# A change to a kernel

A Trainium2 kernel in raw Bass. Each change is traced through the code before it is run; then its result is given, and at the end why.

## The inputs

From the reference program:

~~~python
D_MODEL = 1024
BATCH = 1
SEQ = 256
DEPTH = 1
HG_HEADS = 4
HG_DK = 128
HG_DV = 128
HG_KEY_WIDTH = HG_HEADS * HG_DK
HG_WIDTH = HG_HEADS * HG_DV
HG_CHUNK = 64
MB_HEADS = 8
MB_DH = 64
MB_WIDTH = MB_HEADS * MB_DH
MB_BLOCK = 256
MB_TOPK = 3
MB_QCHUNK = 16
REL_BUCKETS = 32
REL_MAX_DIST = 128
N_GROUPS = 4
EXPERTS_PER_GROUP = 8
N_EXPERTS = N_GROUPS * EXPERTS_PER_GROUP
TOP_K = 2
EXPERT_HIDDEN = 512
MOE_BLOCK = 128
DN_ALPHA = (2.0 * DEPTH) ** 0.25
DN_BETA = (8.0 * DEPTH) ** -0.25
NORM_EPS = 1e-5
IN_SIZES = (HG_KEY_WIDTH, HG_KEY_WIDTH, HG_WIDTH, HG_WIDTH, MB_WIDTH, MB_WIDTH, MB_WIDTH, D_MODEL, D_MODEL)
IN_COLS = sum(IN_SIZES)
DEPTH_2 = 2
FOX_HEADS = 8
FOX_HEAD_DIM = 64
DIFF_HEADS = 4
DIFF_HEAD_DIM = 64
DIFF_V_DIM = 2 * DIFF_HEAD_DIM
FOX_WIDTH = FOX_HEADS * FOX_HEAD_DIM
DIFF_WIDTH = DIFF_HEADS * DIFF_V_DIM
MIX_WIDTH = FOX_WIDTH + DIFF_WIDTH
D_FF = 2816
Q_BLOCK = 128
ROPE_THETA = 10000.0
FFN_RES_WEIGHT = 0.5
IN_COLS_2 = int(sum(IN_SPLITS))
def setup_inputs(seed=0):
    out = dict(first_inputs(seed))
    for name, value in second_inputs(seed + 1).items():
        if name != "x":
            out[name + "_2"] = value
    return out
def setup_inputs(seed=0):
    import zlib
    import numpy as np
    out = dict(_drawn_inputs(seed))
    spreads = {}
    factors = {'lb_logits': 3.875,
     'hg_norm_g': 2.798,
     'rel_bias': 3.114,
     'b_group': 4.058,
     'b_expert': 4.35,
     'ffn1_norm_2': 4.287,
     'lambda_q1_2': 4.528,
     'diff_subln_2': 17.005,
     'ffn2_norm_2': 5.815,
     'final_norm_2': 7.493,
     'mix_norm_2': 2.973,
     'lambda_q2_2': 3.714,
     'lambda_k2_2': 3.305}
    for name, (base, spread) in spreads.items():
        noise = np.random.default_rng([zlib.crc32(name.encode()), seed]).standard_normal(out[name].shape)
        drawn = base * np.exp(spread * noise) if base else spread * noise
        out[name] = __import__('jax').numpy.asarray(drawn.astype(out[name].dtype))
    for name, factor in factors.items():
        out[name] = (out[name] * factor).astype(out[name].dtype)
    return out
~~~

## The kernel

This version passes the check below. Parts that the changes do not touch are left out, as marked.

~~~python
import math
from contextlib import ExitStack
import numpy as np
import concourse.bass as bass
from concourse import mybir
F32 = mybir.dt.float32
F32R = mybir.dt.float32r
I32 = mybir.dt.int32
ALU = mybir.AluOpType
ACT = mybir.ActivationFunctionType
AX = mybir.AxisListType
P = 128
T = 256
TT = T // P
D = 1024
KB = D // P
# ... lines 17 to 19 left out
MB_HEADS = 8
DH = 64
BUCKETS = 32
# ... lines 23 to 25 left out
EXPERTS = GROUPS * PER_GROUP
ROUTED = GROUPS + EXPERTS
TOP_K = 2
LAYERS = 2
D_FF = 2816
# ... lines 31 to 34 left out
PER_SLOT = 24
SLOT = PER_SLOT * P
RING = 8
# ... lines 38 to 41 left out
V_SLOTS = 4
T_BLOCKS = 36
FIRST_SLOTS = 16 + 6
EXPERT_SLOTS = 4
MOE_SLOTS = EXPERTS * EXPERT_SLOTS
MIX_AT = CHUNKS
# ... lines 48 to 54 stand in the diff
LAYER_UNITS = 12
# ... lines 56 to 62 stand in the diff
LAYER_PARAMS = {"ffn1": 8, "mix": 8, "ffn2": 8, "subln": 1, "lam": 4}
ROWS = {"b_router": ROUTED, "forget": LAYERS * 8}
def offsets(widths):
    at, out = 0, {}
# ... lines 67 to 80 left out
class Chain:
# ... lines 82 to 87 left out
    def mark(self, instruction):
        instruction.then_inc(self.sem, 1)
        self.n += 1
    def wait(self):
        self.eng.wait_ge(self.sem, self.n)
# ... lines 93 to 97 left out
def program(nc, x_in, first_w, moe_w, layer_w, consts_in, late_in, iota_in, params_in, rows_in, b_v_in, out):
    ctx = ExitStack()
    with ctx:
        def sb(name, shape, dt=F32):
            return ctx.enter_context(nc.sbuf_tensor(name, shape, dt))
        def overlaid(name, shape, before, parts, after):
            with nc.sbuf_tensor(name, shape, F32) as first:
# ... lines 105 to 111 left out
        def S(name):
            if name not in sems:
                sems[name] = ctx.enter_context(nc.semaphore(name))
            return sems[name]
# ... lines 116 to 124 left out
        ring, w_hi, w_lo = overlaid("ring", [P, RING, SLOT], 2 * SLOT,
                                    {"w_hi": (2, SLOT), "w_lo": (2, SLOT)}, 2 * SLOT)
        x_t = sb("x_t", [P, KB, T])
        h_t = sb("h_t", [P, KB, T])
        sq = sb("sq", [P, KB, T])
        stat = sb("stat", [P, 4, T])
        vtok = sb("vtok", [P, TT, D])
# ... lines 132 to 138 stand in the diff
        ffs = sb("ffs", [P, 6, TT, 8])
        band = sb("band", [P, 8, SUB])
        decays = sb("decays", [P, 2, 4 * NSUB])
        AREA = 14336
        SPLIT = 2 * (KB + 2) * T
        area, h_hi, h_lo, hid_hi, hid_lo = overlaid(
            "area", [P, AREA], AREA - SPLIT,
            {"h_hi": (KB, T), "h_lo": (KB, T), "hid_hi": (2, T), "hid_lo": (2, T)}, 0)
        def carve(sizes, limit=AREA):
            at, got = 0, {}
            for name, shape in sizes.items():
                n = math.prod(shape)
                v = area[:, at:at + n]
                if len(shape) > 1:
                    names = "abcd"[:len(shape)]
                    v = v.rearrange(f"p ({' '.join(names)}) -> p {' '.join(names)}", **dict(zip(names, shape)))
                got[name] = v
                at += n
            assert at <= limit, at
            return got
# ... lines 159 to 162 left out
        b_v = gates[0:1, 0:4, :].rearrange("p a t -> p (a t)")
        band_p = probs[:, :, :, :].rearrange("p (r c) j t -> p r (c j) t", r=2)
        kdec = sq[:, :, :].rearrange("p (r h) t -> p r h t", r=2)
# ... lines 166 to 179 stand in the diff
                       "hid": (2, T), "late": (late_n,)}, AREA - SPLIT)
        qk, od, ncum, rotated = three["qk"], three["od"], three["ncum"], three["rot"]
        scratch = nc.dram_tensor("bias_rows_dram", [8, 2 * T], F32, kind="Internal").ap()
        copies = nc.dram_tensor("bias_copies_dram", [P, MB_HEADS * 2 * T], F32, kind="Internal").ap()
        ps = [ctx.enter_context(nc.psum_tensor(f"bank{i}", [P, 512], F32)) for i in range(8)]
        ring_full = [S(f"ring_full{i}") for i in range(RING)]
        def const(name, parts=P):
            at, n = c_at[name]
            return consts[0:parts, at:at + n]
# ... lines 189 to 200 left out
        def halves(bank):
            return ps[bank][:, :].rearrange("p (a t) -> p a t", a=2)
        def settled(eng):
            eng.sem_inc(S("waits_passed"), 1)
        layer_full = [S(f"layer_full{i}") for i in range(len(RAW))]
        ones, ident = const("ones"), const("ident")
        block = ctx.enter_context(nc.Block())
        @block.sync
        def _(sp):
            def fill(n, src):
                sp.dma_start(ring[:, n % RING, :], src).then_inc(ring_full[n % RING], 16)
            def slot_of(w, at):
                return w[bass.ds(at, 1)].rearrange("a p n -> (a p) n")
            sp.dma_start(x_t[:], x_in).then_inc(S("x_loaded"), 16)
            for n in range(FIRST_SLOTS + 2 * EXPERT_SLOTS):
                if n == 1:
                    sp.dma_start(params[:], params_in).then_inc(S("params_loaded"), 16)
                    sp.dma_start(rows[:], rows_in).then_inc(S("rows_loaded"), 16)
                    sp.dma_start(b_v, b_v_in).then_inc(S("b_v_loaded"), 16)
                    sp.dma_start(consts[:], consts_in).then_inc(S("consts_loaded"), 16)
                if n >= RING and n < FIRST_SLOTS + RING - LAG:
                    sp.wait_ge(S("slot_used"), n - RING + LAG + 1)
                elif n >= RING:
                    sp.wait_ge(S("logits_done"), 1)
                fill(n, first_w[n] if n < FIRST_SLOTS else moe_w[n - FIRST_SLOTS])
# ... lines 226 to 239 stand in the diff
            for i, place in enumerate(RAW):
                sp.dma_start(ring[:, place, :], layer_w[i]).then_inc(layer_full[i], 16)
            with sp.Fori(0, LAYERS * LAYER_SLOTS // len(RAW) - 1) as g:
                for i, place in enumerate(RAW):
                    sp.wait_ge(S("lo_ready"), 2 * len(RAW) * g + 2 * i + 2)
                    sp.dma_start(ring[:, place, :], slot_of(layer_w, len(RAW) * (g + 1) + i))\
                        .then_inc(layer_full[i], 16)
            sp.wait_ge(S("h_made"), KB * (3 * LAYERS + 1))
            sp.dma_start(out, h_t[:]).then_inc(S("stored"), 16)
            sp.wait_ge(S("stored"), 16)
        @block.gpsimd
        def _(pool):
# ... lines 252 to 258 left out
            rows_of = MB_HEADS * 2 * T
# ... lines 260 to 264 left out
            def attention(kind, s0, o0):
                scores, outs = attention_units(kind)
                ends = [last for last, _ in outs]
                for s, (what, c) in enumerate(scores):
# ... lines 269 to 275 left out
                    elif c % 2 == 0:
                        own.mark(n)
                    else:
                        own(n)
                        a, b = probs[:, s % 4, :, :], probs[:, (s - 1) % 4, :, :]
                        pool.tensor_tensor(a, a, b, ALU.add).then_inc(S("probs_ready"), 1)
# ... lines 282 to 288 stand in the diff
            with pool.Fori(0, LAYERS) as layer:
                def norm_lo(norm):
                    for b in range(KB):
                        pool.wait_ge(S("h_hi_ready"), 3 * KB * layer + KB * (norm - 1) + b + 1)
                        settled(pool)
# ... lines 294 to 306 left out
        def _(pe):
            def arrived(n, more=0):
                pe.wait_ge(ring_full[n % RING], 16 * (n // RING + 1) + 16 * more)
                return n % RING
# ... lines 311 to 319 left out
            def half(bank, i, parts=P):
                return ps[bank][0:parts, i * T:(i + 1) * T]
            def column_sums(bank, src, told, n):
                for b in range(KB):
                    if b % 2 == 0:
                        pe.wait_ge(S(told), PAIRS * (n - 1) + b // 2 + 1)
# ... lines 326 to 379 left out
            def out_product(n0, first, src):
                for j in range(KB):
# ... lines 382 to 384 left out
                    if j % 2:
                        last.then_inc(S("wide_done"), 1)
# ... lines 387 to 407 left out
            for u, (what, b) in enumerate(projection_units()):
# ... lines 409 to 415 left out
                if what == "t":
                    for side in range(2):
                        first = (b + side) * KB + (V_SLOTS * PER_SLOT if b >= 12 else 0)
# ... lines 419 to 480 left out
            assigned = routing[:, 0:TT * EXPERTS].rearrange("p (j e) -> p j e", j=TT)
            strict = const("tri_strict")
            pe.matmul(ps[3][:, 0:EXPERTS], strict, assigned[:, 0, :], start=True, stop=True)
            pe.matmul(ps[3][:, EXPERTS:2 * EXPERTS], ones, assigned[:, 0, :], start=True, stop=False)
            pe.matmul(ps[3][:, EXPERTS:2 * EXPERTS], strict, assigned[:, 1, :], start=False, stop=True)
            pe.matmul(ps[3][0:EXPERTS, P:2 * P], assigned[:, 0, :], ones, start=True, stop=False)
            pe.matmul(ps[3][0:EXPERTS, P:2 * P], assigned[:, 1, :], ones, start=False, stop=True)\
# ... lines 488 to 564 stand in the diff
                column_sums(0, sq, "sq_ready", 2 + value)
            def product(out_ap, a_hi, a_lo, b_hi, b_lo, start, stop, **flags):
                first = pe.matmul(out_ap, a_hi, b_hi, start=start, stop=False, **flags)
                pe.matmul(out_ap, a_hi, b_lo, start=False, stop=False, **flags)
                return first, pe.matmul(out_ap, a_lo, b_hi, start=False, stop=stop, **flags)
# ... lines 570 to 572 left out
            with pe.Fori(0, LAYERS) as layer:
# ... lines 574 to 585 left out
                def swiglu(at, f, norm):
                    def gate_up(c, g=0):
# ... lines 588 to 590 left out
                        for side, k in sorted(order, key=lambda n: n[1]) if c == 0 else order:
                            if c == 0 and side == 0:
                                norm_block(norm, k)
                            m0, m = weight_product(half(c % 4, side), at + c, (side * KB + k) * P, h_hi[:, k, :],
                                                   h_lo[:, k, :], start=side == k == 0, stop=k == KB - 1,
                                                   skip_group_check=True)
# ... lines 597 to 599 left out
                    def down(c, g=0, first=False, last=False):
                        part_ready(at + c, "B", g)
                        pe.wait_ge(S("hid_made"), 2 * CHUNKS * layer + f * CHUNKS + c + 5 + 8 * g)
                        for j in range(KB):
# ... lines 604 to 606 left out
                            if last and j % 2:
                                m.then_inc(S("wide_done"), 1)
# ... lines 609 to 624 left out
                for u in range(LAYER_UNITS):
                    if u >= 4:
                        pe.wait_ge(S("proj_read"), FIRST_UNITS + LAYER_UNITS * layer + u - 3)
                    if u < V_SLOTS:
                        part_ready(MIX_AT + u, "A")
                        side = (MIX_AT + u) % 2
                        for j in range(TT):
                            tokens = slice(j * P, (j + 1) * P)
# ... lines 633 to 704 left out
        def _(act):
            own = Chain(act, S("act_own"))
            def root(name, value, out_ap, in_ap, told):
                act.wait_ge(S(name), value)
                act.activation(out_ap, in_ap, ACT.Sqrt).then_inc(S(told), 1)
            def squares(waited, value):
                for p in range(PAIRS):
                    act.wait_ge(S(waited), PAIRS * (value - 1) + p + 1)
                    settled(act)
                    pair = slice(2 * p, 2 * p + 2)
                    act.activation(sq[:, pair, :], x_t[:, pair, :], ACT.Square).then_inc(S("sq_ready"), 1)
            def layer_norm(n, b, told):
                squares("centred", n)
                root("var_ready", n, stat[:, 2, :], stat[:, 1, :], "std_ready")
                for k in range(KB):
                    act.wait_ge(S("scaled"), KB * (n - 1) + k + 1)
                    m = act.activation(x_t[:, k, :], x_t[:, k, :], ACT.Identity, bias=param(b, k))
                    if k % 2:
                        m.then_inc(S(told), 1)
            def attention(kind, s0, o0, extra=None):
                scores, outs = attention_units(kind)
                for s in range(len(scores) + COPY):
# ... lines 727 to 733 left out
                    for o, (end, _) in enumerate(outs):
                        if end == s - COPY:
# ... lines 736 to 738 left out
                            act.copy(probs_t[:, o % 2, :, :], halves(2 + o % 2)).then_inc(S("turned_copied"), 1)
# ... lines 740 to 742 left out
            act.activation(lbs[:, 4:12], lbs[:, 4:12], ACT.Exp).then_inc(S("lb_exp"), 1)
# ... lines 744 to 779 left out
            second = routing[:, 960:960 + TT]
            act.activation(second, second, ACT.Exp).then_inc(S("second_exp"), 1)
            act.wait_ge(S("x_tok_done"), 1)
            for j in range(TT):
# ... lines 784 to 807 stand in the diff
                if first_slot_of is not None:
                    hi_part(first_slot_of, 0, "A")
                root("var_ready", 2 + value, stat[:, 2, :], stat[:, 1, :], "std_ready")
                for b in range(KB if split else 0):
                    act.wait_ge(S("h_made"), KB * (value - 1) + b + 1)
                    settled(act)
                    act.copy(h_hi[:, b, :], h_t[:, b, :]).then_inc(S("h_hi_ready"), 1)
            def hi_part(layer, q, part, more=0, counts=1):
                lo, hi = (0, PART_A * P) if part == "A" else (PART_A * P, SLOT)
                if part == "A":
                    act.wait_ge(layer_full[q % 4], 16 * (LAYER_SLOTS // 4) * layer + 16 * (q // 4 + 1) + 4 * more)
                settled(act)
                act.copy(w_hi[:, q % 2, lo:hi], ring[:, RAW[q % 4], lo:hi]).then_inc(S("hi_ready"), counts)
            def split_step(layer, q, more=0):
                act.wait_ge(S("a_begun"), LAYER_SLOTS * layer + q + 1 + more)
# ... lines 823 to 827 left out
            def swiglu(layer, f):
                at = FFN2_AT * f
                def gate(c, more):
# ... lines 831 to 833 left out
                    act.activation(three["sg"][:, c % 2, :], ps[c % 4][:, 0:T], ACT.Silu).then_inc(S("silu_done"), 1)
# ... lines 835 to 839 left out
            with act.Fori(0, LAYERS) as layer:
# ... lines 841 to 861 left out
                act.activation(lams[:, 2:4], ps[4][:, 256:258], ACT.Exp).then_inc(S("lam_exp"), 1)
# ... lines 863 to 869 left out
                def mixed_hi(waited, value, lo, hi):
                    act.wait_ge(S(waited), value)
                    settled(act)
                    act.copy(h_hi[:, lo:hi, :], h_t[:, lo:hi, :]).then_inc(S("mix_hi_ready"), 1)
# ... lines 874 to 887 left out
        def _(dve):
            own = Chain(dve, S("dve_own"))
            tt, ts, stt = dve.tensor_tensor, dve.tensor_scalar, dve.scalar_tensor_tensor
            def over(a, n, where=1):
                v = a.unsqueeze(where)
                return v.to_broadcast([*v.shape[:where], n, *v.shape[where + 1:]])
            def attention(kind, s0, o0, extra=None):
                scores, outs = attention_units(kind)
                def scores_in(s):
# ... lines 897 to 902 left out
                    for j in range(TT):
                        add = bias[:, h, P * (1 - j):P * (1 - j) + T] if what == "m" else \
# ... lines 905 to 972 left out
            def layer_norm(n, g):
# ... lines 974 to 976 left out
                for p in range(PAIRS):
                    pair = x_t[:, 2 * p:2 * p + 2, :]
# ... lines 979 to 990 left out
            tt(lbs[:, 8:12], l1, lbs[:, 0:4], ALU.subtract).then_inc(S("lb_shifted"), 1)
# ... lines 992 to 997 left out
            ts(lbs[:, 20:24], param("b_in", 12, 4), DH ** -0.5, None, ALU.mult).then_inc(S("lb_ready"), 1)
# ... lines 999 to 1059 left out
            flat = stat[:, :, :].rearrange("p a t -> p (a t)").rearrange("p (h j t) -> p h j t", h=4, j=TT)
# ... lines 1061 to 1078 left out
            own.wait()
            for j in range(KB):
                dve.wait_ge(S("ab_done"), j + 1)
                own(tt(sq[:, j, :], ps[j % 4][:, 0:T], gates[:, j, :], ALU.mult))
                own(tt(stat[:, j % 2, :], ps[j % 4][:, T:2 * T], gates[:, KB + j, :], ALU.mult))
                tt(sq[:, j, :], sq[:, j, :], stat[:, j % 2, :], ALU.add).then_inc(S("mixed_ready"), 1)
            residual(1, ALPHA, 1.0)
            layer_norm(1, "ln1_g")
# ... lines 1087 to 1098 stand in the diff
                own(tt(key, key, over(rev, TT), ALU.mult))
                own(dve.tensor_reduce(rank, key, AX.X, ALU.max))
                own(tt(where, key, over(rank, values.shape[2], 2), ALU.is_equal))
            dve.wait_ge(S("logits_done"), 1)
# ... lines 1103 to 1105 left out
            tt(shifted, lg, over(gmax, GROUPS, 2), ALU.subtract).then_inc(S("group_shifted"), 1)
# ... lines 1107 to 1116 left out
            tt(second, top2, top1, ALU.subtract).then_inc(S("second_shifted"), 1)
            first_of(masked, top2, const("rev_expert"), keyed, e2)
            tt(assigned, e1, e2, ALU.add).then_inc(S("assigned_ready"), 1)
# ... lines 1120 to 1122 left out
            dve.wait_ge(S("second_exp"), 1)
            own(ts(den, second, 1.0, None, ALU.add))
            own(dve.reciprocal(den, den))
            own(tt(w1, pgrp, den, ALU.mult))
# ... lines 1127 to 1185 stand in the diff
            dve.wait_ge(S("late_loaded"), 16)
            def swiglu(layer, f):
                at = FFN2_AT * f
                def hidden(c, more):
                    n = 2 * CHUNKS * layer + CHUNKS * f + c + more
                    hid = three["hid"][:, c % 2, :]
# ... lines 1192 to 1194 left out
                    tt(hid, three["sg"][:, c % 2, :], ps[c % 4][:, T:2 * T], ALU.mult).then_inc(S("hid_whole"), 1)
                    dve.wait_ge(S("hid_whole"), n + 1)
                    settled(dve)
                    dve.tensor_copy(hid_hi[:, c % 2, :], hid).then_inc(S("hid_hi_made"), 1)
# ... lines 1199 to 1207 left out
            with dve.Fori(0, LAYERS) as layer:
                own.mark(dve.tensor_copy(cur[:, 0:l_n], params[:, bass.ds(p_at["layers"][0] + l_n * layer, l_n)]))
                own(dve.tensor_copy(cur[:, l_n:l_n + 2], consts[:, bass.ds(c_at["lam_init"][0] + 2 * layer, 2)]))
# ... lines 1211 to 1223 left out
                stt(ffs[:, 1, :, :], z, -1.0, z, ALU.mult, ALU.min).then_inc(S("forget_shifted"), 1)
                split_step(layer, MIX_AT + 1)
                dve.wait_ge(S("forget_log"), layer + 1)
                stt(ffs[:, 5, :, :], z, 0.0, ffs[:, 4, :, :], ALU.min, ALU.subtract).then_inc(S("log_f_ready"), 1)
                def rope(r):
                    dve.wait_ge(S("rotated"), 4 * layer + r + 1)
                    pair = qk[:, 2 * r:2 * r + 2, :]
# ... lines 1231 to 1233 left out
                    tt(pair, pair, turned, ALU.add).then_inc(S("rope_done"), 1)
# ... lines 1235 to 1240 left out
                ts(ncum[0:8, :], ps[5][0:8, 0:T], -1.0, None, ALU.mult).then_inc(S("ncum_ready"), 1)
# ... lines 1242 to 1267 left out
                own.wait()
# ... lines 1269 to 1278 left out
def constant_tables():
# ... lines 1280 to 1282 left out
    half = BUCKETS // 2
# ... lines 1284 to 1295 left out
    init = [0.8 - 0.6 * math.exp(-0.3 * n) for n in range(LAYERS)]
    tables = {
        "ident": np.eye(P), "ones": np.ones((P, P)), "tri": idx[:, None] <= idx[None, :],
        "tri_strict": idx[:, None] < idx[None, :], "rot": rot, "band": band.reshape(P, -1),
        "blk": (idx // SUB)[:, None] == np.arange(P // SUB)[None, :],
# ... lines 1301 to 1306 stand in the diff
    angle = np.concatenate([t.astype(np.float32)[:, None] * inv[None, :]] * 2, axis=1)
# ... lines 1308 to 1314 stand in the diff
    k, n = w.shape
    return w.reshape(k // P, P, n // P, P).transpose(1, 2, 0, 3)
def flat(*parts):
    return np.concatenate([p.reshape(P, -1) for p in parts], axis=1)
def slots(a, n):
    full = np.zeros((P, n * SLOT), np.float32)
    full[:, :a.shape[1]] = a
    return full.reshape(P, n, SLOT).transpose(1, 0, 2)
# ... lines 1323 to 1331 left out
def layouts(i):
    w, b = i["w_in"][0], i["b_in"][0]
    at = {}
    first = 0
    for name, n in (("q", 512), ("f", 512), ("v", 512), ("g", 512), ("mq", 512), ("mk", 512), ("mv", 512),
                    ("ga", 1024), ("gb", 1024)):
        at[name] = slice(first, first + n)
# ... lines 1339 to 1341 left out
    router = np.concatenate([i["w_group"][0], i["w_expert"][0]], axis=1).reshape(KB, P, ROUTED).transpose(1, 0, 2)
    first_w = np.concatenate([
        slots(flat(*[sub_blocks(w[:, at[n]]) for n in early]), 4),
        token_major(np.concatenate([w[:, at["v"]], w[:, at["mv"]]], axis=1)),
        slots(flat(*[sub_blocks(w[:, at[n]]) for n in later]), 8),
# ... lines 1347 to 1355 stand in the diff
        for first, name in ((0, "ffn1"), (FFN2_AT, "ffn2")):
            gu, down = i[f"{name}_w_gate_up_2"][n], i[f"{name}_w_down_2"][n]
            gate, up = sub_blocks(gu[:, :D_FF]), sub_blocks(gu[:, D_FF:])
            for c in range(CHUNKS):
                layer_w[at_n + first + c] = flat(gate[:, c], up[:, c], down[c * P:(c + 1) * P])
        w2 = i["w_in_2"][n]
# ... lines 1362 to 1383 left out
    consts, late, iota = constant_tables()
# ... lines 1385 to 1400 left out
~~~

## The check

Each version is built for the chip and then run in the instruction-level simulator with its race detector on. The run must end, and the outputs must be finite and agree with the reference within bounds. A version can fail by a data race, a semaphore race, a deadlock, NaN or inf, wrong values, a read of memory that it has not written, or a refusal by the build. The simulator fills memory that was never written with NaN and refuses most reads of bytes that still belong to an earlier tile. The race detector takes semaphore waits and drains, with what follows from them, as order. Queue order serves between TensorE's matmuls and transposes, except in the row-tile case below; on another engine it does not order a compute instruction's write after an earlier compute instruction's read, whatever the distance. It also counts as data races, when nothing orders them, two engines on one PSUM bank and 32-partition quadrant, reads included; two matmuls from different row tiles of one tiling mode into one bank and quadrant; and two Pool instructions in which different Q7 cores both read or both write the same 16 partitions, the cores being counted from each operand's start partition. A wait on an engine's compute instruction covers its earlier compute instructions. Most reads of SBUF or PSUM bytes last written under another tensor's name are refused, padding included.

## Change 1, to the kernel above

~~~diff
--- before.py
+++ after.py
@@ -48,7 +48,9 @@
 FFN2_AT = MIX_AT + V_SLOTS + 8
 LAYER_SLOTS = FFN2_AT + CHUNKS
 LAYER_AT = FIRST_SLOTS + MOE_SLOTS
-WIN = 128
+WIN = 32
+WINDOWS = T // WIN
+GROUP = P // WIN
 ASSIGNED = T * TOP_K
 ROUTER_AT = 8 * P
 FIRST_UNITS = 22
@@ -56,7 +58,7 @@
 LOCAL = T + P
 CONSTS = {"ident": P, "ones": P, "tri": P, "tri_strict": P, "rot": P, "band": SUB * SUB,
           "blk": P // SUB, "rev_group": GROUPS, "rev_expert": EXPERTS, "bucket": T,
-          "lam_init": 2 * LAYERS}
+          "lam_init": 2 * LAYERS, "full": WINDOWS - 1}
 LATE = {"cos": T, "sin": T, "causal": TT * T, "forget": LAYERS * KB * 8}
 PARAMS = {"b_in": T_BLOCKS, "lb": 8, "hg_g": 4, "ln1_g": 8, "ln1_b": 8, "ln2_g": 8, "ln2_b": 8,
           "rel": 8, "final": 8, "layers": LAYERS * 29}
@@ -132,7 +134,7 @@
         probs = sb("probs", [P, 4, TT, T])
         probs_t = sb("probs_t", [P, 2, TT, T])
         small = sb("small", [P, 4, 4, TT])
-        meta = sb("meta", [1, 4 * EXPERTS], I32)
+        meta = sb("meta", [1, 2 * EXPERTS], I32)
         lbs = sb("lbs", [P, 24])
         negb = sb("negb", [P, 4])
         lams = sb("lams", [P, 8])
@@ -166,14 +168,10 @@
         hg_scores = h_t[:, :, :].rearrange("p (h j) t -> p h j t", j=TT)
         wide = h_t[:, :, :].rearrange("p n (d t) -> p n d t", d=SUB)
         bias_row = probs_t[0:8, 0, :, :].rearrange("p a t -> p (a t)")
-        two = carve({"xs": (KB, ASSIGNED + WIN), "ys": (KB, ASSIGNED + WIN), "mixw_t": (ASSIGNED // P, T),
-                     "sg": (4 * WIN,), "hid": (4, WIN)})
-        xs, ys, mixw_t = two["xs"], two["ys"], two["mixw_t"]
-        before_ys = ys.rearrange("p k n -> p (k n)")
-        pick, mixw, mixw_2 = (before_ys[:, TT * ASSIGNED * i:TT * ASSIGNED * (i + 1)]
-                              .rearrange("p (j n) -> p j n", j=TT) for i in range(3))
-        iota = before_ys[:, 3 * TT * ASSIGNED:3 * TT * ASSIGNED + ASSIGNED]
-        ys_tok = area[:, 0:ASSIGNED // P * D].rearrange("p (i n) -> p i n", i=ASSIGNED // P)
+        two = carve({"iota": (WINDOWS * P,), "pick": (TT, WIN), "share": (TT, P), "picked": (2, P), "picked_t": (2, P),
+                     "share_t": (T,), "sg": (P,), "hid": (P,), "hid_t": (P,), "y": (2, P)})
+        iota, pick, share, picked, picked_t, share_t, y = (
+            two[n] for n in ("iota", "pick", "share", "picked", "picked_t", "share_t", "y"))
         routing = probs[:, 0:2, :, :].rearrange("p r a t -> p (r a t)")
         counts_t = probs[0:EXPERTS, 2, :, :].rearrange("p a t -> p (a t)")
         three = carve({"qk": (16, T), "rot": (2, 2, T), "od": (4, T), "ncum": (T,), "sg": (2, T),
@@ -226,14 +224,14 @@
             sp.wait_ge(S("meta_ready"), 1)
             with sp.Fori(0, EXPERTS // 2 - 1) as pair:
                 for half in range(2):
-                    before = sp.value_load(meta[0:1, bass.ds(2 * EXPERTS + 2 * pair + half + 1, 1)],
+                    before = sp.value_load(meta[0:1, bass.ds(EXPERTS + 2 * pair + half + 1, 1)],
                                            min_val=1, max_val=EXPERTS + ASSIGNED // WIN)
                     for i in range(EXPERT_SLOTS):
                         if i == 0:
                             sp.wait_ge(S("down_done"), before)
                         fill(FIRST_SLOTS + EXPERT_SLOTS * half + i,
                              slot_of(moe_w, 2 * EXPERT_SLOTS * (pair + 1) + EXPERT_SLOTS * half + i))
-            before = sp.value_load(meta[0:1, 3 * EXPERTS - 1:3 * EXPERTS], min_val=1,
+            before = sp.value_load(meta[0:1, 2 * EXPERTS - 1:2 * EXPERTS], min_val=1,
                                    max_val=EXPERTS + ASSIGNED // WIN)
             sp.wait_ge(S("down_done"), before)
             settled(sp)
@@ -282,7 +280,8 @@
             attention("moba", 0, 0)
             pool.wait_ge(S("router_in"), PAIRS)
             pool.dma_start(iota, iota_in).then_inc(S("iota_loaded"), 16)
-            pool.memset(xs[:, :, ASSIGNED:], 0.0).then_inc(S("xs_zero"), 1)
+            pool.memset(y, 0.0)
+            pool.memset(share_t, 0.0).then_inc(S("combine_zero"), 1)
             pool.wait_ge(S("x_updates"), 2 * PAIRS)
             pool.dma_start(three["late"], late_in).then_inc(S("late_loaded"), 16)
             own.restart()
@@ -488,77 +487,77 @@
                 .then_inc(S("counts_done"), 1)
             pe.wait_ge(S("counts_ready"), 1)
             few = strict[0:EXPERTS, 0:EXPERTS]
-            pe.matmul(ps[2][:, 128:128 + EXPERTS], counts_t[:, 0:P], few, start=True, stop=True)
             pe.matmul(ps[2][:, 160:160 + EXPERTS], counts_t[:, P:2 * P], ident[0:EXPERTS, 0:EXPERTS],
                       start=True, stop=True)
             pe.matmul(ps[2][:, 192:192 + EXPERTS], counts_t[:, P:2 * P], few, start=True, stop=True)\
                 .then_inc(S("starts_done"), 1)
+            x_tok = vtok
+            def combine(start, told=None):
+                for side in range(2):
+                    for g in range(GROUP):
+                        rows_of = slice(WIN * g, WIN * (g + 1))
+                        m = pe.matmul(half(4 + g, side), y[rows_of, side, :], share_t[rows_of, :],
+                                      start=start and side == 0, stop=True, skip_group_check=True)
+                        if told and side:
+                            m.then_inc(S(told), 1)
+            def expert_weights(n0, at, pair):
+                if at % SLOT < D:
+                    arrived(n0 + at // SLOT, pair)
+                    settled(pe)
+                return ring[:, (n0 + at // SLOT) % RING, at % SLOT:at % SLOT + D]
             pe.wait_ge(S("x_tok_ready"), 1)
-            pe.wait_ge(S("pick_ready"), 1)
-            for k in range(KB):
-                if k >= 4:
-                    pe.wait_ge(S("xs_ready"), k - 3)
-                for j in range(TT):
-                    last = pe.matmul(ps[4 + k % 4][:, :], vtok[:, j, k * P:(k + 1) * P], pick[:, j, :],
-                                     start=j == 0, stop=j == TT - 1)
-                last.then_inc(S("gathered"), 1)
-            pe.wait_ge(S("mixw_ready"), 1)
-            for i in range(ASSIGNED // P):
-                for j in range(TT):
-                    last = pe.transpose(ps[i // 2][:, i % 2 * T + j * P:i % 2 * T + (j + 1) * P],
-                                        mixw[:, j, i * P:(i + 1) * P], ident)
-            last.then_inc(S("mixw_turned"), 1)
-            pe.wait_ge(S("xs_ready"), KB)
-            pe.wait_ge(S("xs_zero"), 1)
-            pe.wait_ge(S("mixw_t_ready"), 1)
+            pe.wait_ge(S("combine_zero"), 1)
+            combine(True)
+            pe.wait_ge(S("meta_ready"), 1)
             with pe.Fori(0, EXPERTS // 2) as pair:
                 for odd in range(2):
-                    packed = pe.value_load(meta[0:1, bass.ds(3 * EXPERTS + 2 * pair + odd, 1)], min_val=1,
-                                           max_val=4 * 64 * ASSIGNED + 4 * 63 + T // WIN)
-                    assert EXPERTS + ASSIGNED // WIN < 64 and T // WIN < 4
-                    start, before, passes = packed // 256, packed // 4 % 64, packed % 4
+                    packed = pe.value_load(meta[0:1, bass.ds(2 * pair + odd, 1)], min_val=1,
+                                           max_val=16 * (EXPERTS + ASSIGNED // WIN) + WINDOWS)
+                    before, passes = packed // 16, packed % 16
                     n0 = FIRST_SLOTS + EXPERT_SLOTS * odd
-                    def weight(i):
-                        at = i % PER_SLOT * P
-                        if i % PER_SLOT == 0:
-                            arrived(n0 + i // PER_SLOT, pair)
-                            settled(pe)
-                        return ring[:, (n0 + i // PER_SLOT) % RING, at:at + P]
                     with pe.Fori(0, passes) as w:
-                        at = nc.s_assert_within(start + WIN * w, 0, ASSIGNED,
-                                                skip_runtime_bounds_check_because="it begins at an assigned token")
-                        for m in range(8):
-                            for k in range(KB):
-                                last = pe.matmul(ps[m // 4][:, m % 4 * WIN:(m % 4 + 1) * WIN], weight(m * KB + k),
-                                                 xs[:, k, bass.ds(at, WIN)], start=k == 0, stop=k == KB - 1)
-                            if m % 4 == 3:
-                                last.then_inc(S("up_done"), 1)
+                        pe.wait_ge(S("select_ready"), before + w + 1)
+                        settled(pe)
+                        for j in range(TT):
+                            for g in range(GROUP):
+                                m = pe.matmul(ps[2][WIN * g:WIN * (g + 1), 0:T], pick[:, j, :],
+                                              x_tok[:, j, T * g:T * (g + 1)], start=j == 0, stop=j == TT - 1)
+                        m.then_inc(S("picked_done"), 1)
+                        pe.wait_ge(S("y_ready"), before + w + 1)
+                        pe.wait_ge(S("share_t_ready"), before + w + 1)
+                        settled(pe)
+                        combine(False)
+                        pe.wait_ge(S("picked_ready"), before + w + 1)
+                        settled(pe)
                         for side in range(2):
-                            pe.wait_ge(S("hid_ready"), 2 * before + 2 * w + side + 1)
-                            settled(pe)
-                            for j in range(KB):
-                                for k in range(2):
-                                    last = pe.matmul(ps[2 + j // 4][:, j % 4 * WIN:(j % 4 + 1) * WIN],
-                                                     weight(64 + side * 16 + j * 2 + k), two["hid"][:, 2 * side + k, :],
-                                                     start=side == k == j % 4 == 0, stop=side == k == 1,
-                                                     skip_group_check=True)
-                        last.then_inc(S("down_done"), 1)
+                            m = pe.transpose(ps[1][:, P * (1 + side):P * (2 + side)], picked[:, side, :], ident)
+                        m.then_inc(S("picked_turned"), 1)
+                        for j in range(TT):
+                            m = pe.transpose(ps[2][:, T + j * P:T + (j + 1) * P], share[:, j, :], ident)
+                        m.then_inc(S("share_turned"), 1)
+                        pe.wait_ge(S("picked_t_ready"), before + w + 1)
+                        settled(pe)
+                        for k in range(KB):
+                            weights = expert_weights(n0, k * D, pair)
+                            tokens = picked_t[:, k % 2, k // 2 * WIN:(k // 2 + 1) * WIN]
+                            for g in range(GROUP):
+                                m = pe.matmul(ps[0][WIN * g:WIN * (g + 1), 0:T], tokens, weights[:, T * g:T * (g + 1)],
+                                              start=k == 0, stop=k == KB - 1)
+                        m.then_inc(S("up_done"), 1)
+                        pe.wait_ge(S("hid_ready"), before + w + 1)
+                        settled(pe)
+                        pe.transpose(ps[1][:, 0:P], two["hid"], ident).then_inc(S("hid_turned"), 1)
+                        pe.wait_ge(S("hid_t_ready"), before + w + 1)
+                        settled(pe)
+                        for k in range(4):
+                            weights = expert_weights(n0, (KB + k) * D, pair)
+                            tokens = two["hid_t"][:, k * WIN:(k + 1) * WIN]
+                            for g in range(GROUP):
+                                m = pe.matmul(ps[3][WIN * g:WIN * (g + 1), 0:T], tokens, weights[:, T * g:T * (g + 1)],
+                                              start=k == 0, stop=k == 3)
+                        m.then_inc(S("down_done"), 1)
             pe.wait_ge(S("moe_done"), 1)
-            for i in range(ASSIGNED // P):
-                for k in range(KB):
-                    b = 2 * (i % 2) + k // 4
-                    if i >= 2 and k % 4 == 0:
-                        pe.wait_ge(S("ys_tok_copied"), 2 * (i - 2) + k // 4 + 1)
-                    last = pe.transpose(ps[b][:, k % 4 * P:(k % 4 + 1) * P], ys[:, k, i * P:(i + 1) * P], ident)
-                    if k % 4 == 3:
-                        last.then_inc(S("ys_tok_done"), 1)
-            pe.wait_ge(S("ys_tok_copied"), 2 * (ASSIGNED // P))
-            for k in range(KB):
-                for i in range(ASSIGNED // P):
-                    last = pe.matmul(half(4 + k // 2, k % 2), ys_tok[:, i, k * P:(k + 1) * P], mixw_t[:, i, :],
-                                     start=i == 0, stop=i == ASSIGNED // P - 1)
-                if k % 2:
-                    last.then_inc(S("wide_done"), 1)
+            combine(False, "wide_done")
             column_sums(0, x_t, "x_updates", 2)
             column_sums(1, sq, "sq_ready", 2)
             def norm_sum(value):
@@ -784,24 +783,27 @@
                 for i in range(2):
                     m = act.copy(vtok[:, j, i * 512:(i + 1) * 512], ps[4 + 2 * j + i][:, :])
             m.then_inc(S("x_tok_ready"), 1)
-            for k in range(KB):
-                act.wait_ge(S("gathered"), k + 1)
-                act.copy(xs[:, k, 0:ASSIGNED], ps[4 + k % 4][:, :]).then_inc(S("xs_ready"), 1)
             act.wait_ge(S("meta_ready"), 1)
+            act.sem_inc(S("y_ready"), 1)
+            act.sem_inc(S("share_t_ready"), 1)
             with act.Fori(0, EXPERTS) as e:
-                passes = act.value_load(meta[0:1, bass.ds(EXPERTS + e, 1)], min_val=1, max_val=T // WIN)
-                before = act.value_load(meta[0:1, bass.ds(2 * EXPERTS + e, 1)], min_val=0,
-                                        max_val=EXPERTS + ASSIGNED // WIN)
+                packed = act.value_load(meta[0:1, bass.ds(e, 1)], min_val=1,
+                                        max_val=16 * (EXPERTS + ASSIGNED // WIN) + WINDOWS)
+                before, passes = packed // 16, packed % 16
                 with act.Fori(0, passes) as w:
-                    for side in range(2):
-                        act.wait_ge(S("up_done"), 2 * before + 2 * w + side + 1)
-                        act.activation(two["sg"][:, side * T:(side + 1) * T], ps[side][:, 0:T], ACT.Silu)\
-                            .then_inc(S("moe_silu"), 1)
-            for n in range(2 * (ASSIGNED // P)):
-                act.wait_ge(S("ys_tok_done"), n + 1)
-                i, k = n // 2, n % 2
-                act.copy(ys_tok[:, i, k * 512:(k + 1) * 512], ps[2 * (i % 2) + k][:, :])\
-                    .then_inc(S("ys_tok_copied"), 1)
+                    act.wait_ge(S("picked_done"), before + w + 1)
+                    settled(act)
+                    act.copy(picked, ps[2][:, 0:T].rearrange("p (s n) -> p s n", s=2)).then_inc(S("picked_ready"), 1)
+                    act.wait_ge(S("share_turned"), before + w + 1)
+                    settled(act)
+                    act.copy(share_t, ps[2][:, T:2 * T]).then_inc(S("share_t_ready"), 1)
+                    act.wait_ge(S("up_done"), before + w + 1)
+                    settled(act)
+                    act.activation(two["sg"], ps[0][:, 0:P], ACT.Silu).then_inc(S("moe_silu"), 1)
+                    act.wait_ge(S("down_done"), before + w + 1)
+                    settled(act)
+                    act.copy(y, ps[3][:, 0:T].rearrange("p (s n) -> p s n", s=2)).then_inc(S("y_ready"), 1)
+            act.copy(lbs[:, 0:1], lbs[:, 4:5]).then_inc(S("moe_done"), 1)
             layer_norm(2, "ln2_b", "x_updates")
             def norm(value, split=True, first_slot_of=None):
                 squares("x_updates", 2 + value)
@@ -1087,12 +1089,13 @@
             def table(at, n):
                 return routing[:, at:at + TT * n].rearrange("p (j n) -> p j n", j=TT)
             logits, e1, e2 = table(64, ROUTED), table(192, EXPERTS), table(256, EXPERTS)
-            masked, keyed, pos = table(320, EXPERTS), table(384, EXPERTS), table(448, EXPERTS)
+            masked, keyed, rank_of = table(320, EXPERTS), table(384, EXPERTS), table(448, EXPERTS)
+            shares = table(832, EXPERTS)
             chosen, keyed_g, shifted = table(512, GROUPS), table(544, GROUPS), table(896, GROUPS)
             penalty = table(576, GROUPS)
             gmax, rank, gsum, pgrp = (routing[:, a:a + TT] for a in (608, 610, 612, 614))
             top1, top2, den, w1, w2 = (routing[:, a:a + TT] for a in (616, 618, 620, 622, 624))
-            pos1, pos2, second = (routing[:, a:a + TT] for a in (626, 628, 960))
+            second = routing[:, 960:960 + TT]
             assigned = table(0, EXPERTS)
             def first_of(values, best, rev, key, where):
                 own(tt(key, values, over(best, values.shape[2], 2), ALU.is_equal))
@@ -1127,59 +1130,50 @@
             own(tt(w2, w1, second, ALU.mult))
             dve.wait_ge(S("counts_done"), 1)
             cnt, passes = counts_t[:, 0:P], counts_t[:, P:2 * P]
+            more = counts_t[:, 2 * P:2 * P + WINDOWS - 1]
             own(dve.tensor_copy(cnt, ps[3][0:EXPERTS, P:2 * P]))
-            assert T == 2 * WIN
-            ts(passes, cnt, WIN + 0.5, 1.0, ALU.is_gt, ALU.add).then_inc(S("counts_ready"), 1)
+            own(ts(more, const("full", EXPERTS), cnt[:, 0:1], None, ALU.is_lt))
+            own(dve.tensor_reduce(cnt[:, 1:2], more, AX.X, ALU.add))
+            ts(passes, const("ones", EXPERTS), cnt[:, 1:2], None, ALU.add).then_inc(S("counts_ready"), 1)
+            own(stt(rank_of, ps[3][:, 0:TT * EXPERTS].rearrange("p (j n) -> p j n", j=TT), 1.0, assigned,
+                    ALU.add, ALU.mult))
+            own(tt(shares, e1, over(w1, EXPERTS, 2), ALU.mult))
+            own(tt(keyed, e2, over(w2, EXPERTS, 2), ALU.mult))
+            own(tt(shares, shares, keyed, ALU.add))
             dve.wait_ge(S("starts_done"), 1)
-            own(dve.tensor_copy(routing[0:1, 672:672 + 3 * EXPERTS], ps[2][0:1, 128:128 + 3 * EXPERTS]))
-            starts_f, passes_f, before_f = (routing[0:1, 672 + i * EXPERTS:672 + (i + 1) * EXPERTS] for i in range(3))
-            packed = routing[0:1, 768:768 + EXPERTS]
-            own(stt(packed, starts_f, 64.0, before_f, ALU.mult, ALU.add))
-            own(stt(packed, packed, 4.0, passes_f, ALU.mult, ALU.add))
-            dve.tensor_copy(meta[:], routing[0:1, 672:672 + 4 * EXPERTS]).then_inc(S("meta_ready"), 1)
-            own(dve.tensor_copy(routing[:, 640:672], ps[2][:, 128:160]))
-            own(tt(pos, ps[3][:, 0:TT * EXPERTS].rearrange("p (j n) -> p j n", j=TT),
-                   over(routing[:, 640:672], TT), ALU.add))
-            for e, where in ((e1, pos1), (e2, pos2)):
-                own(tt(keyed, e, pos, ALU.mult))
-                own(dve.tensor_reduce(where, keyed, AX.X, ALU.add))
+            own(dve.tensor_copy(routing[0:1, 704:704 + 2 * EXPERTS], ps[2][0:1, 160:160 + 2 * EXPERTS]))
+            passes_f, before_f = (routing[0:1, 704 + i * EXPERTS:704 + (i + 1) * EXPERTS] for i in range(2))
+            packed_f = routing[0:1, 768:768 + EXPERTS]
+            own.mark(stt(packed_f, before_f, 16.0, passes_f, ALU.mult, ALU.add))
+            own.wait()
+            dve.tensor_copy(meta[0:1, EXPERTS:2 * EXPERTS], before_f)
+            dve.tensor_copy(meta[0:1, 0:EXPERTS], packed_f).then_inc(S("meta_ready"), 1)
             dve.wait_ge(S("iota_loaded"), 16)
-            for j in range(TT):
-                p1, p2 = pos1[:, j:j + 1], pos2[:, j:j + 1]
-                own(ts(pick[:, j, :], iota, p1, None, ALU.is_equal))
-                m = stt(pick[:, j, :], iota, p2, pick[:, j, :], ALU.is_equal, ALU.add)
-            m.then_inc(S("pick_ready"), 1)
-            for j in range(TT):
-                p1, p2 = pos1[:, j:j + 1], pos2[:, j:j + 1]
-                own(ts(mixw[:, j, :], iota, p1, w1[:, j:j + 1], ALU.is_equal, ALU.mult))
-                own(ts(mixw_2[:, j, :], iota, p2, w2[:, j:j + 1], ALU.is_equal, ALU.mult))
-                m = tt(mixw[:, j, :], mixw[:, j, :], mixw_2[:, j, :], ALU.add)
-            m.then_inc(S("mixw_ready"), 1)
-            dve.wait_ge(S("mixw_turned"), 1)
-            for i in range(2):
-                m = dve.tensor_copy(mixw_t[:, 2 * i:2 * i + 2, :], halves(i))
-            m.then_inc(S("mixw_t_ready"), 1)
-            dve.wait_ge(S("mixw_ready"), 1)
+            dve.wait_ge(S("meta_ready"), 1)
             with dve.Fori(0, EXPERTS) as e:
-                start = dve.value_load(meta[0:1, bass.ds(e, 1)], min_val=0, max_val=ASSIGNED)
-                passes_r = dve.value_load(meta[0:1, bass.ds(EXPERTS + e, 1)], min_val=1, max_val=T // WIN)
-                before = dve.value_load(meta[0:1, bass.ds(2 * EXPERTS + e, 1)], min_val=0,
-                                        max_val=EXPERTS + ASSIGNED // WIN)
+                packed = dve.value_load(meta[0:1, bass.ds(e, 1)], min_val=1,
+                                        max_val=16 * (EXPERTS + ASSIGNED // WIN) + WINDOWS)
+                before, passes_r = packed // 16, packed % 16
                 with dve.Fori(0, passes_r) as w:
-                    at = nc.s_assert_within(start + WIN * w, 0, ASSIGNED,
-                                            skip_runtime_bounds_check_because="it begins at an assigned token")
-                    for side in range(2):
-                        dve.wait_ge(S("moe_silu"), 2 * before + 2 * w + side + 1)
-                        tt(two["hid"][:, 2 * side:2 * side + 2, :],
-                           two["sg"][:, side * T:(side + 1) * T].rearrange("p (k n) -> p k n", k=2),
-                           ps[side][:, T:2 * T].rearrange("p (k n) -> p k n", k=2), ALU.mult)\
-                            .then_inc(S("hid_ready"), 1)
-                    dve.wait_ge(S("down_done"), before + w + 1)
-                    for half in range(2):
-                        m = dve.tensor_copy(ys[:, 4 * half:4 * half + 4, bass.ds(at, WIN)],
-                                            ps[2 + half][:, :].rearrange("p (k n) -> p k n", k=4))
-                    m.then_inc(S("ys_written"), 1)
-            dve.memset(lams[:, 7:8], 0.0).then_inc(S("moe_done"), 1)
+                    first = nc.s_assert_within(w * P, 0, (WINDOWS - 1) * P,
+                                               skip_runtime_bounds_check_because="an expert has at most T tokens")
+                    for j in range(TT):
+                        place = rank_of[:, j, bass.ds(e, 1)]
+                        ts(pick[:, j, :], iota[:, bass.ds(first, WIN)], place, None,
+                           ALU.is_equal)
+                        m = ts(share[:, j, :], iota[:, bass.ds(first, P)], place,
+                               shares[:, j, bass.ds(e, 1)], ALU.is_equal, ALU.mult)
+                    m.then_inc(S("select_ready"), 1)
+                    dve.wait_ge(S("picked_turned"), before + w + 1)
+                    settled(dve)
+                    dve.tensor_copy(picked_t, ps[1][:, P:3 * P].rearrange("p (s n) -> p s n", s=2))\
+                        .then_inc(S("picked_t_ready"), 1)
+                    dve.wait_ge(S("moe_silu"), before + w + 1)
+                    settled(dve)
+                    tt(two["hid"], two["sg"], ps[0][:, P:2 * P], ALU.mult).then_inc(S("hid_ready"), 1)
+                    dve.wait_ge(S("hid_turned"), before + w + 1)
+                    settled(dve)
+                    dve.tensor_copy(two["hid_t"], ps[1][:, 0:P]).then_inc(S("hid_t_ready"), 1)
             residual(2, ALPHA, 1.0)
             layer_norm(2, "ln2_g")
             dve.sem_inc(S("hid_made"), 4)
@@ -1301,6 +1295,7 @@
         "rev_group": np.tile(np.arange(GROUPS, 0, -1), (P, 1)),
         "rev_expert": np.tile(np.arange(EXPERTS, 0, -1), (P, 1)),
         "bucket": np.concatenate([by_distance, np.zeros((P - BUCKETS, T))]),
+        "full": np.tile(WIN * np.arange(1, WINDOWS) + 0.5, (P, 1)),
         "lam_init": np.tile(np.array([[v, 1.0 - v] for v in init]).reshape(1, -1), (P, 1)),
     }
     inv = (1.0 / (np.float32(10000.0) ** (np.arange(0, DH, 2, dtype=np.float32) / np.float32(DH)))).astype(np.float32)
@@ -1308,7 +1303,8 @@
     causal = np.stack([np.where(t[None, :] <= (idx + j * P)[:, None], 0.0, NEG) for j in range(TT)], 1)
     late = {"cos": np.tile(np.cos(angle).T, (2, 1)), "sin": np.tile(np.sin(angle).T, (2, 1)),
             "causal": causal.reshape(P, -1)}
-    iota = np.tile(np.arange(ASSIGNED), (P, 1))
+    iota = np.tile((1 + WIN * np.arange(WINDOWS)[:, None, None] + np.arange(WIN)[None, None, :]
+                    + np.zeros((1, GROUP, 1))).reshape(1, WINDOWS * P), (P, 1))
     pack = lambda names, of: np.concatenate([np.asarray(of[n], np.float32) for n in names], axis=1)
     return pack(CONSTS, tables), pack(("cos", "sin", "causal"), late), iota.astype(np.float32)
 def sub_blocks(w):
@@ -1347,9 +1343,9 @@
         slots(flat(ab, sub_blocks(i["w_out"][0]), router), 6)])
     moe_w = np.empty((MOE_SLOTS, P, SLOT), np.float32)
     for e in range(EXPERTS):
-        up, down = sub_blocks(i["w_gate_up"][0, e]), sub_blocks(i["w_down"][0, e])
-        moe_w[4 * e:4 * e + 4] = slots(flat(up[:, 0:2], up[:, 4:6], up[:, 2:4], up[:, 6:8],
-                                            down[:, :, 0:2], down[:, :, 2:4]), 4)
+        up = i["w_gate_up"][0, e].reshape(KB, P, 2, GROUP, P).transpose(1, 0, 3, 2, 4)
+        down = i["w_down"][0, e].reshape(4, P, D).transpose(1, 0, 2)
+        moe_w[4 * e:4 * e + 4] = slots(flat(up, down), 4)
     layer_w = np.empty((LAYERS * LAYER_SLOTS, P, SLOT), np.float32)
     for n in range(LAYERS):
         at_n = n * LAYER_SLOTS
~~~

### Trace

1. Hunks in order.
- Constants: `WIN` 128 to 32, `WINDOWS` = 8, `GROUP` = 4, const `full` 7 wide.
- `meta` becomes [1, 64].
- Area carve `two`: iota 1024, pick 64, share 256, picked 256, picked_t 256, share_t 256, sg 128, hid 128, hid_t 128, y 256.
- SP: `meta` indices 32+e.
- Pool: zeroes `y` and `share_t`, increments `combine_zero`.
- PE: one count matmul gone, gather and final transposes gone, new loop on banks 0 to 3, combine into banks 4 to 7.
- ACT and DVE: matching loops.
- DVE routing: ranks, shares, packed meta.
- Host: iota table, expert weight order.

2. Space. The carve sums to 2752 of 14336 words. `three["late"]` starts at 4096+1024+1024+256+512+512 = 7424, so the late DMA misses it. The split halves start at 9216, also clear. `consts` grows 28 bytes per partition and `meta` shrinks.

3. Counts. `more` is `full < cnt`, with full = 32.5, 64.5 and so on up to 224.5. Count 0 gives 1 pass, 32 gives 1, 33 gives 2, 256 gives 8. The scratch `cnt[:, 1:2]` is written after the comparison, each step inside `own(...)`. Columns 256 to 262 of `counts_t` lie inside its 512.

4. Meta. Bank 2 holds passes at 160 and exclusive sums at 192; the copy places them at 704 and 736, with packed at 768 to 799. `shares` occupies 832 to 895 and `shifted` begins at 896, so nothing overlaps. Packed is 16*before+passes, passes at most 8. Total passes are at most 32+16 = 48. SP reads before[e+1] at 32+e+1; its last read is 63 = before[31], meaning experts 0 to 30 are finished. Bytes of `meta` come from two DVE copies, and the increment on the later one covers the earlier. PE, which lost its indirect waits, gets `pe.wait_ge(S("meta_ready"), 1)`.

5. Selection. `rank_of` = (earlier tokens + 1) * assigned, so 0 means unassigned; iota starts at 1. For w=0 the first 32 entries are 1..32, repeated four times; w=7 starts at column 896 and ends at 1024. `pick` takes 32 columns, `share` 128. Both top-two shares enter `shares`; e1 and e2 differ, so their sum is sound.

6. Picking. `ps[2][32g:32g+32, 0:T]` receives channels 256g onward, K=128, M=32: a column tile with start 0, 32, 64 or 96. Do four open groups in one bank clear one another? The Trainium skill's PSUM page says `first_mm` clears the bank only on the quadrants written, and the groups are in different quadrants. j=1 therefore accumulates.

7. Transposes. `picked[(g,slot), side]` becomes `picked_t[:, side, 32g+slot]`; block k uses side k%2 and column group k//2, that is channels 256(k//2)+128(k%2). Host order for up is [P, k, g, gate/up, 128], so `weights[:, 256g:256g+256]` is gate g then up g. The gate lands in bank 0 columns 0:128 and up in 128:256. `hid_t` group k is hidden block k, and down is [P, 4, D] at (8+k)*1024. Twelve blocks of 1024 fill four slots of 3072 exactly; `arrived` runs for k = 0, 3, 6 and then 9.

8. Combine. K=32 at rows 32g, both operands on those rows. Row tile g writes only bank 4+g, so different row tiles never share a bank. `combine(True)` has first_mm on side 0; side 1 then finds bits clear and overwrites. Later passes accumulate in both halves. The earlier ACT reads of banks 4 to 7 are closed by `x_tok_ready`. Is `y` read unwritten in the first pass? Pool's `memset(y, 0.0)` precedes the `share_t` memset that increments `combine_zero`, and PE waits on it.

9. Semaphores, first trip: `y_ready` and `share_t_ready` are 1 from ACT's `sem_inc`. Those carry no data; they admit the zero combine. Trip n waits n+1, meaning n real copies. Final `combine(False, "wide_done")` follows `moe_done`, attached to an ACT instruction after the last `y` copy. It increments at side 1 for g=0..3: four increments, each with both halves of bank 4+g complete.

10. Bank conflicts, trip n:
- Bank 2: ACT reads 0:T; PE writes share transposes only after `picked_ready`. ACT reads T:2T; PE writes picks of n+1 after `hid_ready` n, which follows the silu, later in ACT's stream. Closed.
- Bank 1: DVE reads P:3P; PE writes 0:P after `hid_ready`, behind `picked_t_ready`. The `hid_t` read is awaited too.
- Bank 0: ACT's read precedes `moe_silu`, DVE's precedes `hid_ready`; PE rewrites next trip.
- Bank 3: ACT copies `y` while PE fills bank 2; PE's next down follows `y_ready`. At n=0, DVE's `rank_of` read precedes `meta_ready`.

11. SBUF reuse. `pick` and `share` for n+1 are written after `hid_turned` n, past both their PE readers. `share_t` is overwritten after `share_turned`, behind the combine. `y` is overwritten after `down_done`, behind the combine. `sg` n+1 waits `up_done` n+1, behind PE's wait on `hid_ready` n. `hid_t` n+1 waits `hid_turned` n+1, behind down n. `picked` and `picked_t` close likewise.

12. Deadlock? PE: picked_done, picked_ready, turned, picked_t, up, hid, hid_t, down. ACT: picked, share_t, silu, y. DVE: select, picked_t, hid, hid_t. Each wait's producer stands earlier in that cycle, for one pass or the 48th.

13. Area contents before step two: Pool's iota DMA and memsets follow `router_in`. Most of the first carve's readers sit in lines left out; the removed `xs` memset touched the same low area at that point. That alone proves nothing for every byte, but the gate reads visible on DVE precede residual and layer norm.

14. Ring tail. Even experts use slots 6, 7, 0, 1 and odd ones 2 to 5. The raw layer loads after before[31] are consistent if RAW is the first set, whose line is left out. ACT's split writes come after its last `down_done`.

15. Operand rules. `rank_of[:, j, bass.ds(e, 1)]` is a pointer scalar at a register offset, as is the share. All are [P, 1], float32, partition 0. Whether a register-held address is accepted there, the Trainium skill does not say. No printed line refuses it. DVE instructions in the loop take at most one PSUM input, and Pool touches none.

16. Weighing. Layout, counts, bank ownership and reuse all close. The riskiest new access is PE's pick matmul into bank 2 against ACT's `share_t` read, closed by `pe.wait_ge(S("hid_ready"), before + w + 1)`. The remaining doubts are the build's acceptance of dynamic pointer scalars and the unseen first carve. The forecast is a pass.

Verdict before the run: it passes the check (chance of passing: 77 in 100).

### Result

The version passed the check. It also gave the right result on a Trainium2 chip.

## Why change 1 passed

A near version failed with a data race:

~~~text
RaceCondition: Single-core race (core 0)
READ(meta) without proper synchronization with prior op WRITE(meta) which is DVE instruction #336, but this READ is only synchronized with DVE instructions through #335.
Prior Instruction I-7629 : DVE TensorCopy out=[dt.int32@meta_set:[[64, 1], [1, 32]]] in=[dt.float32@probs_set+768:[[2048, 1], [1, 32]]]  update:S[meta_ready]++1
Current Instruction I-1580 :  PE TensorLoad out=[R[PE_tmp_load_meta_1573]] in=[dt.int32@meta_set:R[PE_tmp_1578][[64, 1], [1, 1]], dt.int32@meta_set:R[PE_tpb_base_hi][[64, 1], [1, 1]]] 
~~~

From that version to this one:

~~~diff
--- before.py
+++ after.py
@@ -508,6 +508,6 @@
             pe.wait_ge(S("x_tok_ready"), 1)
             pe.wait_ge(S("combine_zero"), 1)
-            pe.wait_ge(S("starts_read"), 1)
             combine(True)
+            pe.wait_ge(S("meta_ready"), 1)
             with pe.Fori(0, EXPERTS // 2) as pair:
                 for odd in range(2):
@@ -1147,5 +1147,5 @@
             own.mark(stt(packed_f, before_f, 16.0, passes_f, ALU.mult, ALU.add))
             own.wait()
-            dve.tensor_copy(meta[0:1, EXPERTS:2 * EXPERTS], before_f).then_inc(S("starts_read"), 1)
+            dve.tensor_copy(meta[0:1, EXPERTS:2 * EXPERTS], before_f)
             dve.tensor_copy(meta[0:1, 0:EXPERTS], packed_f).then_inc(S("meta_ready"), 1)
             dve.wait_ge(S("iota_loaded"), 16)
~~~

The easiest place to break was PE's first `pe.value_load(meta[0:1, bass.ds(2 * pair + odd, 1)]`. DVE fills `meta` with two copies: columns 32 to 63 from `before_f`, then columns 0 to 31 from `packed_f`. PE reads the second group. The old kernel had no PE wait on `meta_ready`, but PE waited on `pick_ready`, `mixw_ready` and `mixw_t_ready`, all incremented by DVE after its `meta` copy. This change removes those waits. In the new code `pe.wait_ge(S("meta_ready"), 1)` replaces them. Its increment sits on the last copy, and by the check's stated rule a wait on an engine's compute instruction covers its earlier compute instructions, so both copies are covered.

The near version had `pe.wait_ge(S("starts_read"), 1)`, incremented by the copy into `meta[0:1, EXPERTS:2 * EXPERTS]`. The message says PE's TensorLoad I-1580 was ordered only through DVE #335, while the write is #336, I-7629, a 32-element copy that increments `meta_ready`. The earlier `before_f` copy is likely #335. The differing lines thus order PE behind the packed copy. `combine(True)` reads no `meta`, so the wait may stand after it.

The trace in hindsight. The forecast was right. Step 4 decided it: it named PE's lost indirect waits, quoted the `meta_ready` wait and noted that the later copy's increment covers the earlier. Step 16 ranked a bank 2 access as riskier, while the near run failed at step 4's place. The recounts agree: 2752 words in the carve, late data at 7424, split halves at 9216, at most 48 passes, weight arrivals at k = 0, 3, 6 and 9. Step 13 and the RAW order in step 14 rested on left-out lines. The pass, with the chip run, settles step 15's doubt about pointer scalars at register offsets and found no fault in the unseen first carve.

To carry over. When a change removes waits between a producer and an engine that loads registers from its table, check that the engine is still ordered after the producer's last write to the columns it loads, for example by a wait on that write or on a later compute instruction of the producer; a wait on an earlier write to the same tensor is not enough.
